# A change to a kernel

A Trainium2 kernel in Tile. Each change is traced through the code before it is run; then its result is given, and at the end why.

## The inputs

From the reference program:

~~~python
D_MODEL = 1024
BATCH = 1
SEQ = 256
DEPTH = 2
GRID_W = 64
CTX_LEN = 256
N_HEADS_NA = 8
HEAD_DIM_NA = 64
D_NA = N_HEADS_NA * HEAD_DIM_NA
WIN_R = 8
WIN_C = 16
Q_BLK_C = 16
HALO_C = Q_BLK_C + WIN_C
N_HEADS_SSD = 8
HEAD_DIM_SSD = 64
D_SSD = N_HEADS_SSD * HEAD_DIM_SSD
N_GROUPS_SSD = 2
D_STATE = 128
D_CONV = 5
CHUNK = 128
DT_MIN = 1e-3
DT_MAX = 1e-1
ROPE_BASE = 10000.0
D_MIX = D_NA + D_SSD
GN = N_GROUPS_SSD * D_STATE
CONV_CH = D_SSD + 2 * GN
OFF_K = D_NA
OFF_V = 2 * D_NA
OFF_Z = 3 * D_NA
OFF_XBC = OFF_Z + D_SSD
OFF_DT = OFF_XBC + CONV_CH
D_IN_PROJ = OFF_DT + 2 * N_HEADS_SSD
D_FF = 2816
N_EXPERTS = 8
TOP_K = 2
D_FF_EXPERT = 3584
N_DENSE = (DEPTH + 1) // 2
N_MOE = DEPTH // 2
DEEPNORM_ALPHA = (2.0 * DEPTH) ** 0.25
DEEPNORM_BETA = (8.0 * DEPTH) ** -0.25
LN_EPS = 1e-5
RMS_EPS = 1e-5
kernel_name = 'hybrid_natten_ssd_moe_deepnorm_dit'
_drawn_inputs = setup_inputs
def setup_inputs(seed: int = 0) -> dict:
    key = jax.random.key(seed)
    ks = jax.random.split(key, 24)
    f32 = jnp.float32
    nrm = lambda k, shape, s: jax.random.normal(k, shape, f32) * s
    dt0 = jnp.exp(jax.random.uniform(ks[11], (DEPTH, 2, N_HEADS_SSD), f32, math.log(DT_MIN), math.log(DT_MAX)))
    return {
        'x': nrm(ks[0], (BATCH, SEQ, D_MODEL), 1.0),
        'c': nrm(ks[1], (BATCH, D_MODEL), 1.0),
        'ctx': nrm(ks[2], (BATCH, CTX_LEN, D_MODEL), 1.0),
        'c_ctx': nrm(ks[3], (D_MODEL,), 1.0),
        'w_mod': nrm(ks[4], (DEPTH, D_MODEL, 6 * D_MODEL), 0.5 * D_MODEL ** -0.5),
        'b_mod': nrm(ks[5], (DEPTH, 6 * D_MODEL), 0.01),
        'w_in': nrm(ks[6], (DEPTH, D_MODEL, D_IN_PROJ), D_MODEL ** -0.5),
        'w_out': nrm(ks[7], (DEPTH, D_MIX, D_MODEL), DEEPNORM_BETA * D_MIX ** -0.5),
        'na_rpb': nrm(ks[8], (DEPTH, N_HEADS_NA, 2 * WIN_R - 1, 2 * WIN_C - 1), 0.1),
        'conv_w': nrm(ks[9], (DEPTH, D_CONV, CONV_CH), D_CONV ** -0.5),
        'conv_b': nrm(ks[10], (DEPTH, CONV_CH), 0.01),
        'dt_bias': dt0 + jnp.log(-jnp.expm1(-dt0)),
        'a_log': jnp.log(jax.random.uniform(ks[12], (DEPTH, 2, N_HEADS_SSD), f32, 1.0, 16.0)),
        'd_skip': 1.0 + nrm(ks[13], (DEPTH, N_HEADS_SSD), 0.01),
        'ssd_norm_w': 1.0 + nrm(ks[14], (DEPTH, D_SSD), 0.01),
        'ln_g': 1.0 + nrm(ks[15], (DEPTH, 2, D_MODEL), 0.01),
        'ln_b': nrm(ks[16], (DEPTH, 2, D_MODEL), 0.01),
        'ffn_w_gate': nrm(ks[17], (N_DENSE, D_MODEL, D_FF), D_MODEL ** -0.5),
        'ffn_w_up': nrm(ks[18], (N_DENSE, D_MODEL, D_FF), D_MODEL ** -0.5),
        'ffn_w_down': nrm(ks[19], (N_DENSE, D_FF, D_MODEL), DEEPNORM_BETA * D_FF ** -0.5),
        'router_w': nrm(ks[20], (N_MOE, D_MODEL, N_EXPERTS), D_MODEL ** -0.5),
        'moe_w_gate': nrm(ks[21], (N_MOE, N_EXPERTS, D_MODEL, D_FF_EXPERT), D_MODEL ** -0.5),
        'moe_w_up': nrm(ks[22], (N_MOE, N_EXPERTS, D_MODEL, D_FF_EXPERT), D_MODEL ** -0.5),
        'moe_w_down': nrm(ks[23], (N_MOE, N_EXPERTS, D_FF_EXPERT, D_MODEL), DEEPNORM_BETA * D_FF_EXPERT ** -0.5),
    }
def setup_inputs(seed=0):
    import zlib
    import numpy as np
    out = dict(_drawn_inputs(seed))
    spreads = {}
    factors = {'b_mod': 3.467, 'na_rpb': 8.0, 'conv_b': 7.844, 'd_skip': 8.0, 'ssd_norm_w': 7.823}
    for name, (base, spread) in spreads.items():
        noise = np.random.default_rng([zlib.crc32(name.encode()), seed]).standard_normal(out[name].shape)
        drawn = base * np.exp(spread * noise) if base else spread * noise
        out[name] = __import__('jax').numpy.asarray(drawn.astype(out[name].dtype))
    for name, factor in factors.items():
        out[name] = (out[name] * factor).astype(out[name].dtype)
    return out
~~~

## The kernel

This version passes the check below. Parts that the changes do not touch are left out, as marked.

~~~python
import itertools
import math
from contextlib import ExitStack
import numpy as np
import concourse.bass as bass
import concourse.tile as tile
from concourse import mybir
F32 = mybir.dt.float32
F32R = mybir.dt.float32r
I32 = mybir.dt.int32
AF = mybir.ActivationFunctionType
OP = mybir.AluOpType
# ... lines 13 to 15 left out
P = 128
D = 1024
NK = D // P
# ... lines 19 to 21 left out
HD = 64
WIN = 16
NEG = -1e30
ALPHA = (2.0 * DEPTH) ** 0.25
# ... lines 26 to 28 left out
NE = 8
# ... lines 30 to 33 left out
def constants():
    t = np.arange(P)
    le = (t[:, None] <= t[None, :]).astype(np.float32)
    lt = (t[:, None] < t[None, :]).astype(np.float32)
    cols = [np.eye(P, dtype=np.float32), le, lt, le.T, lt.T, np.ones((P, P), np.float32)]
# ... lines 39 to 42 left out
    cols.append(np.concatenate([mask, mask], axis=0))
# ... lines 44 to 55 left out
    cols.append(np.tile(np.arange(256, dtype=np.float32), (P, 1)))
    e = np.arange(NE)
    cols.append(np.tile((e[None, :] < e[:, None]).astype(np.float32).reshape(1, 64), (P, 1)))
    return np.ascontiguousarray(np.concatenate(cols, axis=1).astype(np.float32))
# ... lines 60 to 62 left out
class Build:
# ... lines 64 to 67 left out
        self.uid = 0
        self.filler = []
# ... lines 70 to 73 left out
    def pool(self, es, name, bufs, space=None, side=None):
        kw = dict(name=name, bufs=bufs, reuse_waits="tile")
        if space is not None:
            kw["space"] = space
            if space == DRAM:
                kw.pop("reuse_waits")
        if side is not None:
            kw["side"] = side
        return es.enter_context(self.tc.tile_pool(**kw))
    def bank(self, nm="acc"):
        self.uid += 1
        tag = self.tags.get(nm, "A")
        return self.ps.tile([P, 512], F32, tag=tag, bufs=self.banks[tag], name=f"{nm}{self.uid}")
    def tbank(self, nm="tr"):
        self.uid += 1
        tag = self.tags.get(nm, "T")
        return self.ps.tile([P, 512], F32, tag=tag, bufs=self.banks[tag], name=f"{nm}{self.uid}")
# ... lines 91 to 93 left out
        self.ps = self.pool(self.esps, "ps", 2, PSUM)
# ... lines 95 to 97 left out
    def split_unit(self, src, shape, nm="u"):
        nc = self.nc
        self.uid += 1
        hi = self.sp.tile(shape, F32R, tag="whi", name=f"{nm}h{self.uid}")
        lo = self.sp.tile(shape, F32R, tag="wlo", name=f"{nm}l{self.uid}")
# ... lines 103 to 105 left out
        eng.tensor_tensor(lo, src, hi, op=OP.subtract)
# ... lines 107 to 115 left out
    def drain(g):
        for _ in g:
            pass
# ... lines 119 to 121 left out
        live = [True] * len(parts)
# ... lines 123 to 129 left out
    def setup(self, es):
# ... lines 131 to 133 left out
        self.use_banks(dict(A=6, T=2), {})
        self.dram = self.pool(es, "dram", 1, DRAM)
        self.esraw = ExitStack()
        self.raw = self.pool(self.esraw, "raw", 3, side="right")
        self.modp = self.pool(es, "modp", 1)
        self.sp = self.pool(es, "sp", 4)
        self.small = self.pool(es, "small", 2)
# ... lines 141 to 145 left out
        self.ident = cA[:, C_ID:C_ID + P]
        self.le, self.lt = cA[:, C_LE:C_LE + P], cA[:, C_LT:C_LT + P]
        self.ge, self.gt = cA[:, C_GE:C_GE + P], cA[:, C_GT:C_GT + P]
        self.one = cA[:, C_ONE:C_ONE + P]
# ... lines 150 to 153 left out
        nc.scalar.activation(th, crow, AF.Tanh, scale=0.5)
        nc.vector.tensor_scalar(crow, crow, 0.5, None, op0=OP.mult)
        nc.vector.scalar_tensor_tensor(crow, th, 1.0, crow, op0=OP.add, op1=OP.mult)
        self.sT = cst.tile([P, NK, 32], F32, name="sT")
        nc.gpsimd.memset(self.sT, 0.0)
        tp = self.tbank()
        nc.tensor.transpose(tp[:, :16], crow, self.ident[:16, :16])
# ... lines 161 to 163 left out
        nc.gpsimd.dma_start(brows, a["b_mod"].rearrange("l (v p) -> (l v) p", p=P))
        tp = self.tbank()
        nc.tensor.transpose(tp[:, :96], brows, self.ident[:96, :96])
        bmod = cst.tile([P, 96], F32, name="bmod")
        nc.vector.tensor_copy(bmod, tp[:, :96])
        self.bmod = bmod.rearrange("p (l v j) -> p l v j", l=2, v=6)
# ... lines 170 to 176 stand in the diff
        nc, a, cst = self.nc, self.a, self.cst
        with ExitStack() as est:
            tmp = self.pool(est, "rtmp", 1, side="right")
            rows = tmp.tile([96, P], F32, name="rows")
            nc.gpsimd.dma_start(rows[0:32, :], a["ln_g"].rearrange("l i (j p) -> (l i j) p", p=P))
            nc.gpsimd.dma_start(rows[32:64, :], a["ln_b"].rearrange("l i (j p) -> (l i j) p", p=P))
# ... lines 183 to 186 left out
            tp = self.tbank()
            nc.tensor.transpose(tp[:, :88], rows[:88, :], self.ident[:88, :88])
            nc.tensor.transpose(tp[:, 128:208], crows, self.ident[:80, :80])
# ... lines 190 to 213 left out
    def mod_group(self, l, g, pool):
# ... lines 215 to 228 left out
        bm = pool.tile([P, 512], F32, tag="bm", name=f"bm{l}{g}")
        nc.vector.tensor_copy(bm, pm)
        tp = self.tbank()
        for cc in range(4):
            nc.tensor.transpose(tp[:, cc * P:(cc + 1) * P], bm[:, cc * P:(cc + 1) * P], self.ident)
        tv = tp.rearrange("p (cc i r) -> p cc i r", cc=4, r=32)
# ... lines 235 to 243 left out
    def col_rows(self, dst, cols, pool, plus=0.0, times=1.0):
        nc = self.nc
        self.uid += 1
        gc = pool.tile([P, 16], F32, tag="gc", name=f"gc{self.uid}")
        for i in range(2):
            nc.vector.tensor_scalar(gc[:, i * NK:(i + 1) * NK], cols[i], plus, times, op0=OP.add, op1=OP.mult)
        tp = self.tbank()
        nc.tensor.transpose(tp[:16, :P], gc, self.ident)
        gr = pool.tile([16, P], F32, tag="gr", name=f"gr{self.uid}")
        nc.vector.tensor_copy(gr, tp[:16, :P])
        nc.gpsimd.dma_start(dst.rearrange("s (j p) -> (s j) p", p=P), gr)
    def affine_cols(self, l, which, lnl=None, lni=None):
        nc = self.nc
        sh, sc = (0, 1) if which == 0 else (3, 4)
        m = self.modc[l]
        A = self.small.tile([P, 2, NK], F32, tag="affA", name=f"affA{l}{which}")
        Bc = self.small.tile([P, 2, NK], F32, tag="affB", name=f"affB{l}{which}")
# ... lines 261 to 269 left out
    def modulate(self, src, s, j, A, Bc, m, pooled=False):
        nc = self.nc
        self.uid += 1
        t = self.modp.tile([P, 256], F32, tag="mtmp", bufs=3, name=f"mt{self.uid}")
# ... lines 274 to 282 left out
    def to_mT(self, *args):
        self.drain(self.to_mT_steps(*args))
    def to_mT_steps(self, xh, s, A, Bc, m):
        nc = self.nc
        for j2 in range(4):
# ... lines 288 to 309 left out
        t = pool.tile([P, 6, GRID], F32, tag="bias", bufs=3, name=f"bias{l}{h}")
# ... lines 311 to 323 left out
        for i, ((ah, al), (bh, bl)) in enumerate(pairs):
# ... lines 325 to 330 left out
        ps = self.bank("fm")
# ... lines 332 to 335 left out
    def tm_block(self, raw, m, tts, inner=False):
# ... lines 337 to 350 left out
        ps = [self.bank("tm") for _ in tts]
# ... lines 352 to 356 left out
        for o, tt in zip(ps, tts):
# ... lines 358 to 365 left out
        tp = self.tbank()
        for tt in range(4):
# ... lines 368 to 370 left out
        tv = tp[:, :64].rearrange("p (t r h) -> p r t h", t=4, r=2)
# ... lines 372 to 375 left out
        nc.scalar.activation(e, e, AF.Exp, scale=-1.0)
# ... lines 377 to 389 left out
        tp = self.tbank()
# ... lines 391 to 398 left out
        tp = self.tbank()
# ... lines 400 to 421 left out
        tt0, nt = 2 * s0, 2 * ns
# ... lines 423 to 441 left out
            rt = pp.tile([P, 256], F32, tag="rt", bufs=1, name=f"rt{l}{ch}")
# ... lines 443 to 452 left out
    def mixer(self, l, m, esm, es_live, mix, fill, before_lat=None):
        nc, a, tc = self.nc, self.a, self.tc
        lat_only = l == 1
        tts = [2, 3] if lat_only else [0, 1, 2, 3]
        q0 = 256 if lat_only else 0
        w_in = a["w_in"][l]
        lp = self.pool(es_live, f"lv{l}", 1)
# ... lines 460 to 464 left out
        at = lp.tile([P, 2, 4, 8], F32, name=f"a{l}")
# ... lines 466 to 470 left out
        with ExitStack() as es:
# ... lines 472 to 474 left out
            if lat_only:
# ... lines 476 to 486 left out
                for f in self.filler:
                    self.drain(f)
# ... lines 489 to 540 left out
        self.use_banks(dict(A=6, T=2), {})
    def ssd(self, l, wk, lv, dtt, mix, tts):
# ... lines 543 to 546 left out
        def chunk_state(tt, r):
            xe = wk.tile([P, 8, HD], F32, tag="xe", name=f"xe{l}{tt}{r}")
# ... lines 549 to 557 left out
            t = wk.tile([P, 8, HD], F32, tag="st", bufs=6, name=nm)
# ... lines 559 to 561 left out
            t = wk.tile([P, 8, HD], F32, tag="st", bufs=6, name=nm)
# ... lines 563 to 581 left out
        for tt in tts:
# ... lines 583 to 616 left out
            for r in range(2):
                st = enter[(tt, r)]
# ... lines 619 to 640 left out
    def attention(self, l, wk, qT, kT, v, cmask, mix, tts, q0):
        nc = self.nc
        def scores(lat, tt, h, bias, sm):
# ... lines 644 to 646 left out
            sv = s[:, :nk * P]
# ... lines 648 to 665 left out
        def values(pair, h0, pTs):
# ... lines 667 to 672 left out
            for i, tt in enumerate(pair):
                self.uid += 1
                rs = wk.tile([P, 2, HD], F32, tag="rs", name=f"rs{self.uid}")
# ... lines 676 to 680 left out
            rb = wk.tile([P, 256], F32, tag="rb", name=f"rb{l}{pair[0]}{h0}")
# ... lines 682 to 688 left out
        sms, ps, pTs = {}, {}, {}
        for n in range(len(items) + 2):
            if n < len(items):
# ... lines 692 to 696 left out
                if i == 0 and lat:
                    bias = self.rpb_tile(l, h, wk, cmask)
                ps[n] = scores(lat, tt, h, bias if lat else None, sms[(tt,)])
            if 0 <= n - 1 < len(items):
                pair, h, i = items[n - 1]
                if i == 0:
                    pTs[h % 2] = self.sp.tile([P, 4, 256], F32, tag="whi", name=f"pT{l}{pair[0]}{h}")
                flip(pair[0] == 2, h, i, ps.pop(n - 1), pTs[h % 2])
                if h % 2 and i:
                    values(pair, h - 1, dict(pTs))
            if n % 2 == 1:
                yield
    @staticmethod
    def mix_o(l, mix, j):
        return mix[j][:, :512] if l == 0 else mix[2 + j // 2][:, (j % 2) * 256:(j % 2 + 1) * 256]
    def bcast(self, pool, src, tag, nm):
        t = pool.tile([P, D], F32, tag=tag, name=nm)
# ... lines 714 to 724 stand in the diff
        self.last_pow = nc.gpsimd.tensor_tensor(mv[:, 2:3], mv[:, 2:3], self.mhalf[:, 0:1], op=OP.pow)
        return mv[:, 0:1], mv[:, 2:3]
    def normalise(self, t, over=1.0, stats=None):
        nc = self.nc
        mean, rstd = stats or self.moments(t, over)
        self.uid += 1
        nb = self.small.tile([P, 1], F32, tag="nb", bufs=4, name=f"nb{self.uid}")
        nc.vector.scalar_tensor_tensor(nb, mean, -1.0, rstd, op0=OP.mult, op1=OP.mult)
        nc.scalar.activation(t, t, AF.Identity, scale=rstd, bias=nb)
    def mix_T(self, l, mix, tts, pool):
        nc = self.nc
        n = len(tts)
        mh = pool.tile([P, NK, n * P], F32R, name=f"mxh{l}")
        ml = pool.tile([P, NK, n * P], F32R, name=f"mxl{l}")
        for j in range(NK):
            if j < 4:
                o = self.mix_o(l, mix, j)
                nc.scalar.activation(mh[:, j, :], o, AF.Copy)
                nc.vector.tensor_tensor(ml[:, j, :], o, mh[:, j, :], op=OP.subtract)
            else:
                tp = self.tbank("mx")
                for i, tt in enumerate(tts):
                    nc.tensor.transpose(tp[:, i * P:(i + 1) * P], mix[tt][:, j * P:(j + 1) * P], self.ident)
                tv = tp[:, :n * P]
                w = self.normw[:, l, j - 4:j - 3]
                nc.scalar.activation(mh[:, j, :], tv, AF.Copy, scale=w)
# ... lines 751 to 757 stand in the diff
            hs = slice(half * 512, (half + 1) * 512)
            rw = self.load_cols(a["w_out"][l], half * 512, 512, "wo")
            for i, o in self.tm_block(rw, mx, range(n), inner=(half == 1)):
                tt = tts[i]
                t = ot(tt, f"ot{l}{tt}{half}")
# ... lines 763 to 769 stand in the diff
        if callable(pool):
            gb, bb = pool(a["ln_g"][l, i], a["ln_b"][l, i])
        else:
            gb = self.bcast(pool, a["ln_g"][l, i], "g0", f"lg{l}{i}")
            bb = self.bcast(pool, a["ln_b"][l, i], "g1", f"lb{l}{i}")
        for tt in tts:
            self.affine(xh[tt], dst[tt], gb, bb)
    def affine(self, x, dst, gb, bb):
        for half in range(2):
            hs = slice(half * 512, (half + 1) * 512)
            self.nc.gpsimd.tensor_tensor(dst[:, hs], x[:, hs], gb[:, hs], op=OP.mult)
            self.nc.gpsimd.tensor_tensor(dst[:, hs], dst[:, hs], bb[:, hs], op=OP.add)
    def ffn(self, m, pf, acc, after_ctx, at_lat, before_last, before_down):
# ... lines 783 to 796 left out
        def down(rd, nf, hts, tts, first, g=None):
# ... lines 798 to 830 left out
            hts = [tuple(pf.tile([P, 512], F32R, tag=f"h{x}", bufs=5, name=f"h{x}{f0}_{c}") for x in "hl")
                   for c in range(nf)]
# ... lines 833 to 855 left out
        for tt in tts:
# ... lines 857 to 866 left out
    def route_weights(self, A, Bc, rwt, pm):
# ... lines 868 to 870 left out
        rb = pm.tile([P, NK, NE], F32, name="rb")
        part = pm.tile([P, 2, NE], F32, name="rpart")
        rs = pm.tile([P, 2, NE], F32, name="rsum")
        pick = pm.tile([P, NE], F32, name="rpick")
# ... lines 875 to 878 left out
        tp = self.tbank()
# ... lines 880 to 883 left out
    def route(self, x, stats, rwt, pm):
        nc = self.nc
        rw, rs, pick, ci = rwt
        self.iota = ci[:, 0:256]
        tri = ci[:, 256:320].rearrange("p (a b) -> p a b", a=NE)
        T = lambda shape, nm, dt=F32: pm.tile(shape, dt, name=nm)
        with ExitStack() as e2:
            pr = self.pool(e2, "rt", 1)
            hT = pr.tile([P, NK, 256], F32, name="hT")
            for j4 in range(2):
                for i in range(2):
                    tp = self.bank("hr")
                    for jj in range(4):
                        j = j4 * 4 + jj
                        nc.tensor.transpose(tp[:, jj * P:(jj + 1) * P], x[i][:, j * P:(j + 1) * P], self.ident)
                    nc.scalar.activation(hT[:, j4 * 4:j4 * 4 + 4, i * P:(i + 1) * P],
                                         tp.rearrange("p (j t) -> p j t", j=4), AF.Copy)
            lp = self.tbank("lg")
            for k in range(NK):
                g = k % 4
                nc.tensor.matmul(lp[32 * g:32 * g + 32, :256], rw[:, k, :], hT[:, k, :], start=(k < 4), stop=(k >= 4))
            lgT = pr.tile([P, 256], F32, name="lgT")
            nc.scalar.activation(lgT, lp[:, :256], AF.Copy)
            lp = self.tbank("lg")
# ... lines 908 to 946 stand in the diff
            nc.vector.tensor_tensor(comb, comb, sel, op=OP.mult)
            nc.vector.tensor_reduce(sc[:, 1], comb, AX.X, OP.add)
            nc.vector.reciprocal(sc[:, 2], sc[:, 1])
            nc.vector.tensor_tensor(comb, comb, bc2(sc[:, 2]), op=OP.mult)
            self.tap("lg", lg)
            self.tap("comb", comb)
            self.tap("pos", pos)
        yield
    def route_turns(self, rt, pm):
        nc = self.nc
        sel, comb, pos, cnt = rt
        num = self.iota[:, 0:NE]
        T = lambda shape, nm, dt=F32: pm.tile(shape, dt, name=nm)
        key, rank, oh = T([P, NE], "key"), T([P, NE], "rank"), T([P, NE, NE], "oh")
        sq = [P, NE, NE]
        nc.vector.scalar_tensor_tensor(key, cnt, 8.0, num, op0=OP.mult, op1=OP.subtract)
# ... lines 963 to 967 left out
        sw, turn = T(sq, "sw"), T([P, NE], "turn", I32)
# ... lines 969 to 981 left out
        nc.vector.scalar_tensor_tensor(cap, cap, float(P), few, op0=OP.add, op1=OP.add)
        rest, mx = T([P, NE + 1], "rest", I32), T([P, 1], "kmx")
        nc.vector.tensor_tensor(few, cnt, cap, op=OP.subtract)
        nc.vector.tensor_reduce(mx, few, AX.X, OP.max)
        nc.vector.tensor_copy(rest[:, :NE], few)
        nc.vector.tensor_copy(rest[:, NE:], mx)
        later = T([P, 2, NE], "later")
        nc.vector.tensor_tensor(later, pos, cap[:, None, :].to_broadcast([P, 2, NE]), op=OP.subtract)
        return by_turn, turn, rest, (sel, comb, later)
    def moe_raw(self, src, nm):
        self.uid += 1
        n, f = src.shape[0] // P, src.shape[1]
        self.raw_turn.append(self.raw_turn.pop(0))
        pool = self.mraw[self.raw_turn[-1]]
        t = pool.tile([P, n, f], F32, tag="mraw", name=f"{nm}{self.uid}")
        self.nc.sync.dma_start(t, src.rearrange("(k p) f -> p k f", p=P))
        return t
# ... lines 999 to 1051 stand in the diff
            J["ws"].append(ws)
            yield
    def mm(self, o, xs, wh, wl, first, last):
        nc = self.nc
        n = len(xs)
        if isinstance(xs[0], tuple):
            self.mm3(o, [(x, (wh[i], wl[i])) for i, x in enumerate(xs)], first, last)
            return
        for i, x in enumerate(xs):
# ... lines 1061 to 1069 left out
    def jobs(self, M, todo, J0=None, side=None):
        nc, a, pj = self.nc, self.a, M["pj"]
        g2, acc = M["g2"], M["acc"]
# ... lines 1073 to 1077 left out
        def gate_up(J, c, which):
            src = a["moe_w_gate" if which == 0 else "moe_w_up"][0]
            os = [self.bank("gu") for _ in J["xe"]]
            for kq in range(2):
                rw = self.moe_raw(weights(src, J["e"], kq * 512, (kq + 1) * 512, c * 512, (c + 1) * 512), "mg")
                for kk in range(2):
                    self.pool_share = 1 if J is J0 and c == 0 and which == 0 else 3
                    wh, wl = self.split_unit(rw[:, 2 * kk:2 * kk + 2, :], [P, 2, 512])
                    k0 = kq * 4 + kk * 2
                    for o, xe in zip(os, J["xe"]):
                        self.mm(o, [self.chunk(xe, k0 + i) for i in range(2)],
                                [wh[:, i, :] for i in range(2)], [wl[:, i, :] for i in range(2)], k0 == 0, k0 == 6)
                    self.tick()
            return os
        def act(J, c, g, u):
            hs = []
            for q, w in enumerate(J["w"]):
                h = pj.tile([P, 512], F32, tag="h", bufs=3, name=f"h{J['nm']}{c}{q}")
                if w == P:
# ... lines 1097 to 1103 stand in the diff
                    nc.scalar.activation(h[:w], h[:w], AF.Silu)
                    nc.vector.tensor_tensor(h[:w], h[:w], t, op=OP.mult)
                hs.append(h)
            return hs
        def flip(J, c, hs):
            out = []
            for q, (h, w) in enumerate(zip(hs, J["w"])):
                tp = self.tbank("hT")
                for jj in range(4):
                    nc.tensor.transpose(tp[:, jj * w:(jj + 1) * w], h[:w, jj * P:(jj + 1) * P], self.ident[:w, :w])
                tv = tp[:, :4 * w].rearrange("p (j s) -> p j s", j=4)
                hh = pj.tile([P, 4, P], F32R, tag="hh", bufs=3, name=f"hh{J['nm']}{c}{q}")
                if w == P:
                    hl = pj.tile([P, 4, P], F32R, tag="hl", bufs=2, name=f"hl{J['nm']}{c}{q}")
                    hi, lo = hh, hl
                    out.append((hh, hl))
                else:
                    hi, lo = hh[:, :, :w], hh[:, :, w:]
# ... lines 1122 to 1125 left out
        def down(J, c, hT):
# ... lines 1127 to 1147 left out
            for kq in range(2):
                rd = self.moe_raw(weights(src, J["e"], c * 512 + kq * 256, c * 512 + (kq + 1) * 256, 0, D), "md")
                us = [None, None]
                order = [(kk, half) for kk in range(2) for half in range(2)]
                if c == nch - 1 and kq == 1:
                    order = [(kk, half) for half in range(2) for kk in range(2)]
                for kk, half in order:
                    us[kk] = us[kk] or self.split_unit(rd[:, kk, :], [P, D])
                    wh, wl = us[kk]
                    jj = kq * 2 + kk
                    hs = slice(half * 512, (half + 1) * 512)
                    self.mm(J["y"][half], [self.chunk(hT[0], jj)], [wh[:, hs]], [wl[:, hs]],
                            c == 0 and jj == 0, c == nch - 1 and jj == 3)
        def evac(J):
            if J["side"]:
# ... lines 1163 to 1169 stand in the diff
                                               op0=OP.mult, op1=OP.mult)
        def scatter(J):
            for y, pT in zip(J["ys"], J["pT"]):
                for half in range(2):
                    hs = slice(half * 512, (half + 1) * 512)
                    yh, yl = self.split_unit(y[:, hs], [P, 512])
                    for i in range(2):
                        o = self.tbank("sc")
                        nc.tensor.matmul(o, pT[:, i * P:(i + 1) * P], yh, start=True, stop=False)
                        nc.tensor.matmul(o, pT[:, i * P:(i + 1) * P], yl, start=False, stop=True)
                        nc.vector.tensor_tensor(acc[i][:, hs], acc[i][:, hs], o, op=OP.add)
        few = [n for n in range(len(todo)) if todo[n][2][0][1] < P]
        steps, put = [], 0
        for n in range(len(todo)):
            if n not in few or side is None:
# ... lines 1185 to 1196 left out
        J = {n: {} for n in [*range(len(todo)), "side"]}
        if J0 is not None:
            J[0] = J0
        else:
            first = (0, todo[0]) if todo else ("side", side)
            self.drain(self.slots(J[first[0]], M, *first[1], f"t0_{self.uid}_", not todo))
        prev, late = None, None
        for n, c in steps + [(None, None)]:
# ... lines 1205 to 1215 left out
                scatter(J[late])
                late = None
            if prev is not None:
                down(J[pn], pc, hT)
                if pc == nch - 1:
# ... lines 1221 to 1230 stand in the diff
    def run(self):
        es0 = ExitStack()
        with es0:
            self.setup(es0)
            self.body()
            self.esraw.close()
            self.esps.close()
    def body(self):
        nc, a, tc = self.nc, self.a, self.tc
        stop = self.stop
        modp = self.modp
        tts = [0, 1, 2, 3]
        esm = ExitStack()
        mp = self.pool(esm, "m0", 1, side="right")
        m = (mp.tile([P, NK, 512], F32R, name="mhi0"), mp.tile([P, NK, 512], F32R, name="mlo0"))
        with ExitStack() as e1:
# ... lines 1247 to 1259 left out
            self.drain(self.mod_group(0, 0, modp))
            with tc.high_priority():
                A, Bc = self.affine_cols(0, 0)
# ... lines 1263 to 1270 left out
        with ExitStack() as eX:
# ... lines 1272 to 1285 left out
            mx = self.mix_T(0, mix, tts, self.pool(esx, "mx0", 1, side="right"))
        eR = ExitStack()
        rl = self.pool(eR, "resl", 1)
        resl = {tt: rl.tile([P, D], F32, name=f"res{tt}") for tt in (2, 3)}
        eA = ExitStack()
        accl = self.pool(eA, "accl", 1)
        acc = {tt: accl.tile([P, D], F32, tag=f"al{tt}", name=f"acc{tt}") for tt in (2, 3)}
# ... lines 1293 to 1296 left out
        A, Bc = self.affine_cols(0, 1, 0, 0)
        with ExitStack() as eO:
            po = self.pool(eO, "po0", 1)
            ot = lambda tt, nm: po.tile([P, 512], F32, tag="ot", bufs=2, name=nm)
# ... lines 1301 to 1309 left out
        for tt in tts:
# ... lines 1311 to 1314 left out
        acc.update({tt: pa.tile([P, D], F32, name=f"acc{tt}") for tt in (0, 1)})
        g2 = {}
# ... lines 1317 to 1326 left out
        def after_ctx():
            self.drain(self.close_layer(acc, [0, 1]))
# ... lines 1329 to 1332 left out
        A, Bc = cols1[0]
        self.filler = [self.close_layer(acc, [2, 3])]
        for tt in tts:
# ... lines 1336 to 1343 left out
        def before_lat(two):
            for f in self.filler:
                self.drain(f)
            self.filler = [self.to_mT_steps([acc[2], acc[3]], 1, A, Bc, m)]
            def rows(gain, bias):
                for i, src in enumerate((gain, bias)):
                    nc.scalar.dma_start(two[:, i, :], src.partition_broadcast(P))
                return two[:, 0, :], two[:, 1, :]
            return lambda: self.ln_affine(0, 1, [2, 3], acc, resl, rows)
        eE = ExitStack()
        pe = self.pool(eE, "pe", 1)
        rwt = self.route_load(pe)
        tts = [2, 3]
        mix = {tt: accl.tile([P, D], F32, tag=f"al{tt}", name=f"mix1{tt}") for tt in tts}
# ... lines 1358 to 1364 stand in the diff
        for tt in tts:
            self.tap(f"mix1{tt}", mix[tt])
        if stop in ("proj1", "mix1"):
            esm.close()
            eE.close()
            eA.close()
            eR.close()
            return
# ... lines 1373 to 1423 stand in the diff
                eA.close()
# ... lines 1425 to 1443 stand in the diff
                              for p in [2, 3, 4, 5, 6, 7, 1]]
                with tc.issue_after(gate.ins), tc.issue_after(powed.ins):
                    cols = [0, 2, 3, 4, 5, 6, 7]
                    self.jobs(M, [(turn[t], p, [(0, P if p < 5 else 64)], bt) for t, p in enumerate(cols)], J0,
                              (turn[7], 1, [(0, P), (P, 64)], bt))
                n = nc.values_load(rest[0:1, NE:], min_val=-P, max_val=256)
                with tc.If(n > 0):
                    for e in range(NE):
                        n = nc.values_load(rest[0:1, e:e + 1], min_val=-192, max_val=256)
                        with tc.If(n > 0):
                            self.jobs(M, [], None, (e, e, [(0, P), (P, 64)], later))
            with ExitStack() as eL:
                pa = self.pool(eL, "pa2", 1)
                gb = self.bcast(pa, a["ln_g"][1, 1], "gb", "gb")
                bb = self.bcast(pa, a["ln_b"][1, 1], "bb", "bb")
                for i, t in enumerate(al):
                    mean, rstd = self.moments(t, ALPHA)
# ... lines 1461 to 1492 left out
~~~

## The check

Each version is built for the chip and then run in the instruction-level simulator with its race detector on. The run must end, and the outputs must be finite and agree with the reference within bounds. A version can fail by a data race, a semaphore race, a deadlock, NaN or inf, wrong values, a read of memory that it has not written, or a refusal by the build. The simulator fills memory that was never written with NaN and refuses most reads of bytes that still belong to an earlier tile. Tile gives a tile its slot at its first write; tiles of one tag take their slots in the order in which the code first writes them, while other ready work may be reordered; a deadlock over slots is found when the kernel is built. The race detector takes semaphore waits and drains, with what follows from them, as order. Queue order serves between TensorE's matmuls and transposes, except in the row-tile case below; on another engine it does not order a compute instruction's write after an earlier compute instruction's read, whatever the distance. It also counts as data races, when nothing orders them, two engines on one PSUM bank and 32-partition quadrant, reads included; two matmuls from different row tiles of one tiling mode into one bank and quadrant; and two Pool instructions in which different Q7 cores both read or both write the same 16 partitions, the cores being counted from each operand's start partition. A wait on an engine's compute instruction covers its earlier compute instructions. Most reads of SBUF or PSUM bytes last written under another tensor's name are refused, padding included.

## Change 1, to the kernel above

~~~diff
--- before.py
+++ after.py
@@ -170,7 +170,6 @@
         est.close()
         self.modc = [cst.tile([P, 6, 2, NK], F32, name=f"modc{l}") for l in range(2)]
         self.grow = [self.dram.tile([2, 2, D], F32, name=f"grow{l}") for l in range(2)]
-        self.hrow = self.dram.tile([2, D], F32, name="hrow")
         self.cscr = [self.dram.tile([64, P], F32, name=f"cscr{l}") for l in range(2)]
         self.rscr = [self.dram.tile([64 * (RHD * RW + 1)], F32, name=f"rscr{l}") for l in range(2)]
     def setup_rows(self):
@@ -714,11 +713,14 @@
         self.nc.sync.dma_start(t, src.partition_broadcast(P))
         return t
     def moments(self, t, over=1.0):
-        nc = self.nc
         self.uid += 1
         st = self.small.tile([P, 2, 6], F32, tag="bst", bufs=4, name=f"bst{self.uid}")
         for i in range(2):
-            nc.vector.bn_stats(st[:, i, :], t[:, i * 512:(i + 1) * 512])
+            self.nc.vector.bn_stats(st[:, i, :], t[:, i * 512:(i + 1) * 512])
+        return self.moments_of(st, over)
+    def moments_of(self, st, over=1.0):
+        nc = self.nc
+        self.uid += 1
         mv = self.small.tile([P, 4], F32, tag="mv", bufs=4, name=f"mv{self.uid}")
         nc.vector.bn_aggr(mv[:, 0:2], st)
         nc.vector.tensor_scalar(mv[:, 2:3], mv[:, 1:2], LN_EPS / over ** 2, None, op0=OP.add)
@@ -751,7 +753,7 @@
                 nc.vector.scalar_tensor_tensor(ml[:, j, :], tv, w, mh[:, j, :].bitcast(F32),
                                                op0=OP.mult, op1=OP.subtract)
         return mh, ml
-    def out_proj(self, l, mx, tts, resid, ot, dst, g):
+    def out_proj(self, l, mx, tts, resid, ot, dst, g, each=False):
         nc, a = self.nc, self.a
         n = len(tts)
         for half in range(2):
@@ -763,7 +765,7 @@
                 nc.vector.tensor_tensor(t, o, g[tt // 2][:, hs], op=OP.mult)
                 nc.vector.scalar_tensor_tensor(dst[tt][:, hs], resid[tt][:, hs], ALPHA, t,
                                                op0=OP.mult, op1=OP.add)
-                if half == 1:
+                if half == 1 or each:
                     yield tt
     def ln_affine(self, l, i, tts, xh, dst, pool):
         nc, a = self.nc, self.a
@@ -908,39 +910,34 @@
             for i in range(2):
                 nc.tensor.matmul(lp[:, i * NE:(i + 1) * NE], lgT[:, i * P:(i + 1) * P], pick, start=True, stop=True)
             yield
-            sel, comb, pos = [T([P, 2, NE], n) for n in ("sel", "comb", "pos")]
+            sel, comb = [T([P, 2, NE], n) for n in ("sel", "comb")]
             lg = pr.tile([P, 2, NE], F32, name="lg")
-            cnt = T([P, NE], "cnt")
             gt, eq = [pr.tile([P, 2, NE, NE], F32, name=n) for n in ("gt", "eq")]
             sc = pr.tile([P, 3, 2], F32, name="sc")
             bc2 = lambda ap: ap[:, :, None].to_broadcast([P, 2, NE])
-            nrs = pr.tile([P, 2], F32, name="nrs")
-            for i, (mean, rstd) in enumerate(stats):
-                nc.vector.tensor_scalar(nrs[:, i:i + 1], rstd, -1.0, None, op0=OP.mult)
-                nc.vector.scalar_tensor_tensor(lg[:, i], rs[:, 1], mean, lp[:, i * NE:(i + 1) * NE],
-                                               op0=OP.mult, op1=OP.subtract)
-                nc.vector.scalar_tensor_tensor(lg[:, i], lg[:, i], nrs[:, i:i + 1], rs[:, 0],
+            sh = pr.tile([P, 2, NE], F32, name="sh")
+            for i, (nb, rstd) in enumerate(stats):
+                nc.vector.scalar_tensor_tensor(sh[:, i], rs[:, 1], nb, rs[:, 0], op0=OP.mult, op1=OP.add)
+            for i, (nb, rstd) in enumerate(stats):
+                nc.vector.scalar_tensor_tensor(lg[:, i], lp[:, i * NE:(i + 1) * NE], rstd, sh[:, i],
                                                op0=OP.mult, op1=OP.add)
-            for i in range(2):
-                me = lg[:, i, :, None].to_broadcast([P, NE, NE])
-                ot = lg[:, i, None, :].to_broadcast([P, NE, NE])
-                nc.vector.tensor_tensor(gt[:, i], ot, me, op=OP.is_gt)
-                nc.vector.tensor_tensor(eq[:, i], ot, me, op=OP.is_equal)
-                nc.vector.tensor_tensor(eq[:, i], eq[:, i], tri, op=OP.mult)
+            me = lg[:, :, :, None].to_broadcast([P, 2, NE, NE])
+            ot = lg[:, :, None, :].to_broadcast([P, 2, NE, NE])
+            nc.vector.tensor_tensor(gt, ot, me, op=OP.is_gt)
+            nc.vector.tensor_tensor(eq, ot, me, op=OP.is_equal)
+            nc.vector.tensor_tensor(eq, eq, tri[:, None].to_broadcast([P, 2, NE, NE]), op=OP.mult)
             nc.vector.tensor_tensor(gt, gt, eq, op=OP.add)
             nc.vector.tensor_reduce(sel, gt, AX.X, OP.add)
             nc.vector.tensor_scalar(sel, sel, 1.5, None, op0=OP.is_lt)
             pp = self.tbank("pos")
-            sv = sel.rearrange("p i e -> p (i e)")
-            nc.tensor.matmul(pp[:, 0:16], self.lt, sv, start=True, stop=True)
-            nc.tensor.matmul(pp[:, 16:32], self.one, sv, start=True, stop=True)
-            yield
-            rk = pr.tile([P, 4, NE], F32, name="rk")
-            nc.vector.tensor_copy(rk.rearrange("p i e -> p (i e)"), pp[:, 0:32])
-            nc.vector.tensor_copy(pos[:, 0], rk[:, 0])
-            nc.vector.tensor_tensor(pos[:, 1], rk[:, 1], rk[:, 2], op=OP.add)
-            nc.vector.tensor_tensor(cnt, rk[:, 2], rk[:, 3], op=OP.add)
+            nc.tensor.matmul(pp[:, :2 * NE], self.lt, sel.rearrange("p i e -> p (i e)"), start=True, stop=False)
+            nc.tensor.matmul(pp[:, NE:2 * NE], self.one, sel[:, 0], start=False, stop=True)
+            for i in range(2):
+                nc.tensor.matmul(pp[:, 2 * NE:3 * NE], self.one, sel[:, i], start=(i == 0), stop=(i == 1))
+            pos, cnt = T([P, 2, NE], "pos"), T([P, NE], "cnt")
+            self.ranked = nc.vector.tensor_copy(pos.rearrange("p i e -> p (i e)"), pp[:, 0:2 * NE])
             yield sel, comb, pos, cnt
+            nc.vector.tensor_copy(cnt, pp[:, 2 * NE:3 * NE])
             nc.vector.tensor_reduce(sc[:, 0], lg, AX.X, OP.max)
             nc.vector.tensor_tensor(comb, lg, bc2(sc[:, 0]), op=OP.subtract)
             nc.scalar.activation(comb, comb, AF.Exp)
@@ -999,53 +996,57 @@
     def slots(self, J, M, e, col, tiles, rt, nm, side=False):
         nc, pj = self.nc, M["pj"]
         sel, comb, pos = rt[:3]
-        pt = M["pjs"] if side else pj
+        if side:
+            pt = M["pjs"]
+        else:
+            pt = M["pjx"][M["turn"] % 2]
+            M["turn"] += 1
         J.update(e=e, nm=nm, pT=[], ws=[], xe=[], w=[w for _, w in tiles], side=side)
         for s0, w in tiles:
             sfx = f"s{s0}" if side else ""
-            nb = 1 if side else 2
             nt = f"{nm}{s0}"
             io = self.iota[:, None, s0:s0 + w].to_broadcast([P, P // w, w])
-            pick = [pj.tile([P, P], F32R, tag=f"pick{i}", bufs=1, name=f"pick{nt}{i}") for i in range(2)]
+            pick = [pj.tile([P, P], F32, tag=f"pick{i}", bufs=1, name=f"pick{nt}{i}") for i in range(2)]
             for i in range(2):
                 nc.vector.tensor_scalar(pick[i].rearrange("p (a s) -> p a s", s=w), io, pos[:, i, col:col + 1], sel[:, i, col:col + 1],
                                         op0=OP.is_equal, op1=OP.mult)
             if w == P:
-                xe = tuple(pt.tile([P, NK, P], F32R, tag=f"xe{x}{sfx}", bufs=nb, name=f"xe{x}{nt}") for x in "hl")
+                xe = tuple(pt.tile([P, NK, P], F32R, tag=f"xe{x}{sfx}", bufs=1, name=f"xe{x}{nt}") for x in "hl")
                 hi, lo = xe
             else:
-                xe = pt.tile([P, NK, P], F32R, tag=f"xe{sfx}" if side else "xeh", bufs=nb, name=f"xe{nt}")
+                xe = pt.tile([P, NK, P], F32R, tag=f"xe{sfx}" if side else "xeh", bufs=1, name=f"xe{nt}")
                 hi, lo = xe[:, :, :w], xe[:, :, w:]
-            parts = ((hi, M["xh"]), (lo, M["xl"]))
             for q in range(2):
-                js = slice(q * 4, q * 4 + 4)
-                tp = None
-                for n, (dst, x) in enumerate(parts):
-                    if w == P or n == 0:
-                        tp = self.tbank("xe")
-                    for jj in range(4):
-                        j = q * 4 + jj
-                        o = tp[:, jj * P:jj * P + w] if w == P else tp[:, jj * P + n * w:jj * P + (n + 1) * w]
-                        for i in range(2):
-                            nc.tensor.matmul(o, x[i][:, j * P:(j + 1) * P], pick[i][:, :w],
-                                             start=(i == 0), stop=(i == 1))
-                    if w == P or n == 1:
-                        dst = dst if w == P else xe
-                        tv = tp.rearrange("p (j s) -> p j s", j=4)
-                        if n == 0:
-                            nc.scalar.activation(dst[:, js, :], tv, AF.Copy)
+                tp = self.tbank("xe")
+                for jj in range(4):
+                    j = q * 4 + jj
+                    for i in range(2):
+                        nc.tensor.matmul(tp[:, jj * w:(jj + 1) * w], M["xn"][i][:, j * P:(j + 1) * P], pick[i][:, :w],
+                                         start=(i == 0), stop=(i == 1))
+                for j2 in range(2):
+                    t = self.modp.tile([P, 256], F32, tag="mtmp", bufs=3, name=f"xt{nt}{q}{j2}")
+                    t = t.rearrange("p (j s) -> p j s", j=2)[:, :, :w]
+                    for n in range(2):
+                        j = q * 4 + j2 * 2 + n
+                        A, Bc = [v[:, 1, j:j + 1] for v in M["cols"]]
+                        o = tp[:, (j % 4) * w:(j % 4 + 1) * w]
+                        if n:
+                            nc.scalar.activation(t[:, n], o, AF.Identity, scale=A, bias=Bc)
                         else:
-                            nc.vector.tensor_copy(dst[:, js, :], tv)
-                        yield
+                            nc.vector.tensor_scalar(t[:, n], o, A, Bc, op0=OP.mult, op1=OP.add)
+                    js = slice(q * 4 + j2 * 2, q * 4 + j2 * 2 + 2)
+                    nc.scalar.activation(hi[:, js, :], t, AF.Copy)
+                    nc.vector.tensor_tensor(lo[:, js, :], t, hi[:, js, :], op=OP.subtract)
+                yield
             tp = self.tbank("pt")
             for i in range(2):
-                nc.tensor.transpose(tp[:, i * P:(i + 1) * P], pick[i].bitcast(F32), self.ident)
+                nc.tensor.transpose(tp[:, i * P:(i + 1) * P], pick[i], self.ident)
             for i in range(2):
-                nc.tensor.matmul(tp[:, 256:257], pick[i].bitcast(F32), comb[:, i, col:col + 1],
+                nc.tensor.matmul(tp[:, 256:257], pick[i], comb[:, i, col:col + 1],
                                  start=(i == 0), stop=(i == 1))
-            pT = pt.tile([P, 256], F32R, tag=f"pT{sfx}", bufs=nb, name=f"pT{nt}")
+            pT = pt.tile([P, 256], F32R, tag=f"pT{sfx}", bufs=1, name=f"pT{nt}")
             nc.scalar.activation(pT, tp[:, :256], AF.Copy)
-            ws = pt.tile([P, 1], F32, tag=f"ws{sfx}", bufs=nb, name=f"ws{nt}")
+            ws = pt.tile([P, 1], F32, tag=f"ws{sfx}", bufs=1, name=f"ws{nt}")
             nc.vector.tensor_copy(ws, tp[:, 256:257])
             J["xe"].append(xe)
             J["pT"].append(pT)
@@ -1097,7 +1098,7 @@
                     nc.scalar.activation(h, g[q], AF.Silu)
                     nc.vector.tensor_tensor(h, h, u[q], op=OP.mult)
                 else:
-                    t = pj.tile([64, 512], F32, tag="hu", bufs=1, name=f"hu{J['nm']}{c}{q}")
+                    t = self.modp.tile([P, 512], F32, tag="bm", name=f"hu{J['nm']}{c}{q}")[:64]
                     for d, o in ((h[:w], g[q]), (t, u[q])):
                         nc.scalar.activation(d, o[w:], AF.Copy)
                         nc.vector.tensor_tensor(d, d, o[:w], op=OP.add)
@@ -1163,7 +1164,7 @@
                 for y, ws in zip(J["ys"], J["ws"]):
                     nc.vector.scalar_tensor_tensor(y, y, ws, g2, op0=OP.mult, op1=OP.mult)
                 return
-            J["ys"] = [pj.tile([P, D], F32, tag="ys", bufs=1, name=f"ys{J['nm']}")]
+            J["ys"] = [M["pjx"][1].tile([P, D], F32, tag="ys", name=f"ys{J['nm']}")]
             for half in range(2):
                 hs = slice(half * 512, (half + 1) * 512)
                 nc.vector.scalar_tensor_tensor(J["ys"][0][:, hs], J["y"][half], J["ws"][0], g2[:, hs],
@@ -1221,10 +1222,14 @@
                     evac(J[pn])
                     late = pn
             if n is not None:
+                if c == 1 and n == 0:
+                    self.filler.append(M["close"]())
                 if c == 3 and n != "side" and n + 1 < len(todo):
+                    if n == 0:
+                        M["swap"](0)
                     self.filler.append(self.slots(J[n + 1], M, *todo[n + 1], f"t{n + 1}_{self.uid}_"))
                     if n + 1 in few[:1] and side is not None:
-                        M["swap"]()
+                        M["swap"](1)
                         self.filler.append(self.slots(J["side"], M, *side, f"s{self.uid}_", True))
                 prev = (n, c, h)
         scatter(J[late])
@@ -1358,7 +1363,6 @@
         with ExitStack() as eM:
             self.mixer(1, m, esm, eM, mix, [self.mod_group(1, 1, modp), self.mod_group(1, 2, modp)], before_lat)
         cols2 = self.affine_cols(1, 1, 1, 0)
-        self.col_rows(self.hrow, [t[:, 1, :] for t in cols2], modp)
         rwt = self.route_weights(*cols2, rwt, pe)
         g2 = pe.tile([P, D], F32, name="g2")
         nc.sync.dma_start(g2, self.grow[1][1, 1, :].partition_broadcast(P))
@@ -1373,51 +1377,49 @@
         esx = ExitStack()
         mx = self.mix_T(1, mix, tts, self.pool(esx, "mx1", 1, side="right"))
         with eE:
-            self.mraw = [self.pool(eE, "mrawa", 7)]
+            self.mraw = [self.pool(eE, "mrawa", 8)]
             self.raw_turn = [0]
             eX = ExitStack()
             px = self.pool(eX, "px", 1)
             ot = lambda tt, nm: accl.tile([P, 512], F32, tag=f"al{tt}", name=nm)
             g1 = self.bcast(px, self.grow[1][0, 1, :], "g1", "g11")
-            ra, rb = [self.bcast(px, self.hrow[i], f"r{i}", f"r{i}") for i in range(2)]
-            gen = self.out_proj(1, mx, tts, resl, ot, resl, {1: g1})
-            stats = [self.moments(resl[next(gen)])]
-            eM = ExitStack()
-            eM.enter_context(tc.manual_schedule(engines={mybir.EngineType.DVE}))
-            stats += [self.moments(resl[tt]) for tt in gen]
+            gen = self.out_proj(1, mx, tts, resl, ot, resl, {1: g1}, True)
+            sts = {tt: self.small.tile([P, 2, 6], F32, tag="bst", bufs=4, name=f"bst1{tt}") for tt in tts}
+            for n, tt in enumerate(gen):
+                if n == 2:
+                    eM = ExitStack()
+                    eM.enter_context(tc.manual_schedule(engines={mybir.EngineType.DVE}))
+                if n < 2:
+                    nc.vector.bn_stats(sts[tt][:, 0, :], resl[tt][:, :512])
+            for tt in tts:
+                nc.vector.bn_stats(sts[tt][:, 1, :], resl[tt][:, 512:])
+            stats = []
+            for tt in tts:
+                mean, rstd = self.moments_of(sts[tt])
+                nb = self.small.tile([P, 1], F32, tag="nb", bufs=4, name=f"nb1{tt}")
+                stats.append((mean, nb, rstd))
             powed = self.last_pow
+            for mean, nb, rstd in stats:
+                nc.vector.scalar_tensor_tensor(nb, mean, -1.0, rstd, op0=OP.mult, op1=OP.mult)
+            stats = [(nb, rstd) for _, nb, rstd in stats]
             esx.close()
             self.esraw.close()
             al = [resl[2], resl[3]]
             hl = self.pool(eE, "hl", 1, side="right")
-            xhi = [hl.tile([P, D], F32R, name=f"xhi{i}") for i in range(2)]
-            xlo = [hl.tile([P, D], F32R, name=f"xlo{i}") for i in range(2)]
+            xn = [hl.tile([P, D], F32, name=f"xn{i}") for i in range(2)]
             routing = self.route(al, stats, rwt, pe)
-            h2 = [self.sp.tile([P, D], F32, tag="whi", name=f"h2{i}") for i in range(2)]
-            def centre(i):
-                nc.vector.scalar_tensor_tensor(h2[i], al[i], stats[i][0], ra, op0=OP.subtract, op1=OP.mult)
-            def scale(i):
-                nc.vector.scalar_tensor_tensor(h2[i], h2[i], stats[i][1], rb, op0=OP.mult, op1=OP.add)
-                nc.scalar.activation(xhi[i], h2[i], AF.Copy)
             with eM:
                 next(routing)
-                centre(0)
-                scale(0)
-                next(routing)
-                centre(1)
+                for t, x, (nb, rstd) in zip(xn, al, stats):
+                    nc.scalar.activation(t, x, AF.Identity, scale=rstd, bias=nb)
                 rt = next(routing)
-                scale(1)
-                gate = nc.vector.tensor_tensor(xlo[1], h2[1], xhi[1], op=OP.subtract)
-            nc.gpsimd.tensor_tensor(xlo[0], h2[0], xhi[0], op=OP.subtract)
+                gate = self.ranked
             self.drain(routing)
             gb, bb = [self.bcast(accl, a[n][1, 0], f"al{tt}", f"{n}10") for n, tt in (("ln_g", 2), ("ln_b", 3))]
             def close_norm():
-                for t, st in zip(al, stats):
-                    self.normalise(t, stats=st)
+                for t, x in zip(al, xn):
+                    self.affine(x, t, gb, bb)
                     yield
-                    self.affine(t, t, gb, bb)
-                    yield
-            self.filler = [close_norm()]
             eX.close()
             if stop == "route":
                 eE.close()
@@ -1425,19 +1427,24 @@
                 eR.close()
                 return
             with ExitStack() as eJ:
-                pj = self.pool(eJ, "pj", 2)
-                self.mraw.append(self.pool(eJ, "mrawb", 1, side="right"))
-                eB = ExitStack()
-                self.mraw.append(self.pool(eB, "mrawc", 2, side="right"))
-                self.raw_turn = [0, 0, 0, 0, 0, 0, 0, 1, 2, 2]
-                def swap():
-                    eB.close()
-                    self.raw_turn = [i for i in self.raw_turn if i < 2]
-                    M["pjs"] = self.pool(eJ, "pjs", 1, side="right")
+                pj = self.pool(eJ, "pj", 1)
+                eB = [ExitStack(), ExitStack()]
+                self.mraw.append(self.pool(eB[0], "mrawb", 2))
+                self.mraw.append(self.pool(eJ, "mrawc", 1, side="right"))
+                self.mraw.append(self.pool(eB[1], "mrawd", 2, side="right"))
+                self.raw_turn = [0, 0, 0, 0, 0, 0, 0, 0, 2, 3, 3, 1, 1]
+                def swap(n):
+                    eB[n].close()
+                    self.raw_turn = [i for i in self.raw_turn if i != (1, 3)[n]]
+                    if n:
+                        M["pjs"] = self.pool(eJ, "pjs", 1, side="right")
+                    else:
+                        M["pjx"].append(self.pool(eJ, "pjb", 1))
                 ys = lambda: [accl.tile([P, D], F32, tag=f"al{tt}", name=f"yss{tt}") for tt in tts]
-                M = dict(pj=pj, xh=xhi, xl=xlo, g2=g2, acc=al, ys=ys, swap=swap)
+                M = dict(pj=pj, xn=xn, cols=cols2, g2=g2, acc=al, ys=ys, swap=swap, pjx=[pj], turn=0, close=close_norm)
                 J0 = {}
-                self.drain(self.slots(J0, M, 0, 0, [(0, P)], rt, "t0_"))
+                with tc.high_priority():
+                    self.drain(self.slots(J0, M, 0, 0, [(0, P)], rt, "t0_"))
                 bt, turns, rest, later = self.route_turns(rt, pe)
                 sp = (mybir.EngineType.SP,)
                 turn = [0] + [nc.values_load(turns[0:1, p:p + 1], engines=sp, min_val=0, max_val=NE - 1)
~~~

### Trace

1. Hunks in order.
- `setup`: DRAM tile `hrow` removed.
- `moments` split; `moments_of(st)` takes ready statistics (tags `bst`, `mv`, 4 slots each).
- `out_proj`: flag `each` yields after both halves.
- `route`: new `sh`; stats become `(nb, rstd)`; `gt`, `eq` in 4-D; PSUM tile `pp` (tag T) gets four matmuls; `pos`, `cnt` copied from `pp`; one yield fewer.
- `slots`: pool `pt` alternates over `M["pjx"]`; `pick` is F32; gather from `xn`; temporary on tag `mtmp`; `bufs=1`.
- `act`: `hu` moves to `modp` tag `bm`.
- `evac`: `ys` moves to `M["pjx"][1]`.
- `jobs` loop: `close` filler, `swap(0)`, `swap(1)`.
- `body`: `col_rows(self.hrow…)` removed; `mrawa` 8 slots; `sts`, `nb`, `xn`; pools `mrawb` and `mrawc` redeclared; new pools `mrawd`, `pjb`; `high_priority`.

2. Do the groups in `pp` clear each other's bits? NE = 8. Matmul 1 writes columns 0:16 with `start=True`: bank bits cleared, then set on 0:16. Matmul 2 writes 8:16 with `start=False` and adds the tile-0 totals onto the tile-1 prefix, equal to the old `rk[:, 1] + rk[:, 2]`. Matmul 3 writes 16:24 with `start=True`. The Trainium skill, "PSUM — Partial Sum Buffer", states that such a matmul clears bits only, not data, and that matmuls complete in program order. The group on 0:16 is already finished, so its data stays. Matmul 4 adds onto 16:24, giving `cnt`. Columns 0:24 are all written before the copies.

3. Is `cnt` written before it is read? It is yielded empty, and `tensor_copy(cnt, pp[:, 2 * NE:3 * NE])` is traced in `self.drain(routing)`, ahead of `route_turns`. No T tile is requested between the yield and that copy. Both readers of `pp` are on VectorE.

4. Yield count. `route` yields at the logits, at `yield sel, comb, pos, cnt`, and at the end. `next(routing)`, `rt = next(routing)` and the drain match these. `self.ranked` is set before the second yield, so `gate` is defined.

5. Logits. Old: `rstd*(lp − rs1*mean) + rs0`. New: `sh = rs1*nb + rs0` with `nb = −mean*rstd`, then `lp*rstd + sh`: the same value. One PSUM input per instruction. Each operand of `gt`, `eq` has three free dims; `tri[:, None]` broadcasts to [P,2,8,8]. The printed lines do not show a limit that this exceeds.

6. Statistics loop. With `each`, yields run n=0 (tt 2, half 0), n=1 (tt 3, half 0), n=2, n=3 (half 1). `bn_stats` on `[:, :512]` follows the half-0 write for n<2; the `[:, 512:]` halves follow the loop. Both rows of each `sts[tt]` are written before `bn_aggr`. `eM` opens at n=2, after tt 2's half-1 instructions, the same point as the old `next(gen)`. Two `bst`, two `mv`, two `nb` tiles are live against 4 slots.

7. Manual VectorE order against tag `al`. Tiles `ot122`-style share `al2`/`al3` with one slot; `gb`, `bb` come later by DMA and wait for the last `ot` read. In the manual stretch VectorE needs `rstd` from Pool, `lp` from TensorE, which needs ScalarE's `hT` and `lgT` copies. These read `al`, written earlier in VectorE order. The ScalarE `xn` writes need `nb`, traced before `route`. No cycle forms.

8. Gather values. `xn = (x − mean)*rstd`; the matmul gives features on partitions, so `A*o + Bc` with columns `cols2[:, 1, j]` replaces the rows `ra`, `rb` that came from those same columns. Empty slots now hold `Bc` rather than 0, finite; their `ws` and `pT` rows are 0. For w=128 the blocks fill 0:512; for w=64, 0:256, read at `(j % 4) * w`. `t` as [P,2,128][:, :, :w] is written for n=0,1 and only that slice is read.

9. Bank conflict on `tp`? `nc.vector.tensor_scalar(t[:, 0], o…)` and `nc.scalar.activation(t[:, 1], o…)` read one bank from two engines, which the check counts. Both go through one tile, and Tile serialises same-bank pairs of two engines within a tensor. `mix_T` shows `activation` and `scalar_tensor_tensor` on one `tv`, but there a data dependency also orders them; here the order rests on the bank tracker alone.

10. Slots with `bufs=1`. J0 takes `pjx[0]`, turn 1. At n=0, c=3 `swap(0)` appends `pjb` before the generator for J1 starts, so J1 takes index 1; J2 index 0, … J6 index 0, turn 7. `slots(J[n+1])` runs during job n from c=3 and reuses the slot of J[n−1]. Its `xe` was last read in its final `gate_up`. Its `ws` is read in `evac` at step (n,0), its `pT` in `scatter(J[late])` at the next step, both before c=3. `ys` in `pjx[1]` is first made at step (1,0), after the swap, and released by `scatter` before the next `evac`. Jobs inside `If` are side jobs in `pjs`.

11. `close_norm` timing. It overwrites `al` from `xn`, started at (0, c=1). The first `scatter` into `al` is at step (1,1). It has two yields and stands ahead of `slots(J[1])` in `self.filler`; dozens of ticks lie between. `tick` is left out. The readers of the old `al` (`hT` transposes, `xn` writes) are traced earlier. The side job's `ys` on `al2`/`al3` needs `gb`, `bb` released, which happens with `close`, well before job 3's swap.

12. Raw pools. `raw_turn` counts 8, 1, 2, 2 match the slots of indices 0 (`mrawa`), 2 (`mrawc`), 3 (`mrawd`), 1 (`mrawb`). `swap(0)` drops index 1, `swap(1)` index 3. Left stack: `pj`, `mrawb`, then `pjb` after `mrawb` closes; right: `mrawc`, `mrawd`, then `pjs`. Both close from the top. At the swap, `gate_up` has split all its raw tiles; `down` precedes it in the loop.

13. Space, per partition, 8 KiB per raw slot. Old: raw 10 = 80 KiB, `xhi/xlo` 16 KiB, in `pj` `xe` 16, `pT` 2, `hu` 2, `ys` 4: 120 KiB. New before the swap: raw 13 = 104, `xn` 8, `xe` 8, `pT` 1: 121 KiB, about 1 KiB more. After `swap(0)`: `mrawb` frees 16384 bytes, `pjb` takes 8192 + 1024 + 4096 + one padded `ws`, which fits. While `px` lives, `mrawa` grows 8 KiB and `ra`, `rb` free 8 KiB. The total cannot be formed, so the 1 KiB growth stays open.

14. Tag `bm`: `mod_group` is called with `modp`, shape [P,512], same default slots; `hu` writes and reads rows 0:64 only. With one slot, two narrow tiles in `act` run in turn, as under the old `bufs=1`.

15. Weighing. No printed line gives a certain fault. Open risks, in order: a refusal for about 1 KiB more SBUF, and the unseen draining of `close`. The riskiest new access is the two-engine read of `tp` in `slots`, closed by both reads going through the one tile `tp = self.tbank("xe")`. The version is expected to pass.

Verdict before the run: it passes the check (chance of passing: 66 in 100).

### Result

The version passed the check.

## Why change 1 passed

A near version deadlocked:

~~~text
DeadlockException: Deadlock detected!
Tile xet5_1570_0_13901 (needed by I-13914, InstActivation from kernel.py::1035) is waiting for a slot of tag 'xeh' of pool 'pj' (bufs=1); all of that tag's slots are held by xet4_1350_0_12324.
Tile pTt5_1570_0_13963 (needed by I-13964, InstActivation from kernel.py::1045) is waiting for a slot of tag 'pT' of pool 'pj' (bufs=1); all of that tag's slots are held by pTt4_1350_0_12390.
Tile hT1581_13975 (needed by I-13976, InstMatmult from kernel.py::1111) is waiting for a slot of tag 'T' of pool 'ps' (bufs=2); all of that tag's slots are held by pt1579_13958, xe1576_13929.
[cut]
~~~

From that version to this one:

~~~diff
--- before.py
+++ after.py
@@ -997,6 +997,9 @@
         nc, pj = self.nc, M["pj"]
         sel, comb, pos = rt[:3]
-        pt = M["pjs"] if side else M["pjx"][M["turn"] % 2]
-        M["turn"] += 1
+        if side:
+            pt = M["pjs"]
+        else:
+            pt = M["pjx"][M["turn"] % 2]
+            M["turn"] += 1
         J.update(e=e, nm=nm, pT=[], ws=[], xe=[], w=[w for _, w in tiles], side=side)
         for s0, w in tiles:
~~~

The weak point is the parity of `M["turn"]` in `slots`. The change drops `xe`, `pT` and `ws` from two slots to `bufs=1` and alternates the pools `pj` and `pjb` instead. `slots` of job n+1 runs as filler from `c == 3` of job n, so neighbouring jobs must take different pools.

By the code, widths are `P if p < 5 else 64` over `cols`, so `few` is 4, 5, 6. At n=3 the side job's `slots` is queued behind job 4's. The passing version increments only in the `else` branch: jobs 0 to 6 take indices 0, 1, 0, 1, 0, 1, 0.

The near version ran `M["turn"] += 1` for the side job too. Job 4 took turn 4, the side job used up turn 5, and job 5 got turn 6, `pj` again. The message matches: `xet5_1570_0_13901` waits for `xeh` held by `xet4_1350_0_12324`, and `pTt5_1570_0_13963` for `pTt4_1350_0_12390`. Both `T` slots are held by `pt1579_13958` and `xe1576_13929`, likely job 5's, so `hT1581_13975`, likely job 4's `flip`, cannot start. Job 4 then never reaches the `scatter` that frees `pT`. The message is cut, so the rest of the cycle is likely. Before the change, `nb = 1 if side else 2` gave the second slot. The pass is a simulator result; the chip was not run.

The trace in hindsight. Step 10 decided it: "J6 index 0, turn 7" is right, but only because the side job skips the increment, a line the step never quoted. Step 15 ranked the two-engine read of `tp` as riskiest; the near run shows the danger in the pool parity.

One false step: step 7's "`ot122`"; the names are `ot120`, `ot121`, `ot130`, `ot131`. Step 13's 120 and 121 KiB recount correctly.

Steps 10 and 11 rested on left-out lines (the `steps` list, `tick`); step 9 rested on Tile's bank tracking. The result settles, for build and simulator, that SBUF fits, `close` lands before the first `scatter`, and no conflict is counted on `tp`.

To carry over. When two slots of a tag are replaced by two single-slot pools chosen by a counter's parity, list every call that advances the counter, side jobs included, and check that a job prefetched during another never lands in that job's pool.
